# A change to a kernel

A Trainium2 kernel in raw Bass. Each change is traced through the code before it is run; then its result is given, and at the end why.

## The inputs

From the reference program:

~~~python
D_MODEL = 1024
BATCH = 1
SEQ = 512
DEPTH = 1
DEC_BATCH = 1
DEC_SEQ = 1024
PAST_LEN = 128
H_RET = 8
DK_RET = 64
DV_RET = 64
RET_CHUNK = 128
H_MLA = 4
MLA_Q_RANK = 256
MLA_KV_RANK = 128
MLA_NOPE = 128
MLA_ROPE = 64
MLA_V = 128
Q_BLOCK = 128
ROPE_BASE = 10000.0
D_MIX = H_RET * DV_RET + H_MLA * MLA_V
D_IN = 2 * H_RET * DK_RET + 2 * H_RET * DV_RET + MLA_Q_RANK + MLA_KV_RANK + MLA_ROPE
N_GROUPS = 4
EXPERTS_PER_GROUP = 8
N_EXPERTS = N_GROUPS * EXPERTS_PER_GROUP
TOP_K = 2
D_EXPERT = 512
MOE_BLOCK = 128
EPS = 1e-6
kernel_name = 'hymba_retnet_mla_hmoe_encoder'
_drawn_inputs = setup_inputs
def setup_inputs(seed: int = 0) -> dict:
    key = jax.random.key(seed)
    ks = jax.random.split(key, 20)
    f32 = jnp.float32
    nrm = lambda k, shape, scale: jax.random.normal(k, shape, f32) * scale
    base_decay = -(5.0 + jnp.arange(H_RET, dtype=f32)) * math.log(2.0)
    return {
        'x_prompt': nrm(ks[0], (BATCH, SEQ, D_MODEL), 1.0),
        'x_sample': nrm(ks[1], (DEC_BATCH, DEC_SEQ, D_MODEL), 1.0),
        'g_mix': 1.0 + nrm(ks[2], (DEPTH, D_MODEL), 0.01),
        'w_in': nrm(ks[3], (DEPTH, D_MODEL, D_IN), D_MODEL ** -0.5),
        'ret_log_decay': base_decay[None, None, :] + nrm(ks[4], (DEPTH, 2, H_RET), 0.1),
        'ret_gn_g': 1.0 + nrm(ks[5], (DEPTH, H_RET * DV_RET), 0.01),
        'mla_q_norm_g': 1.0 + nrm(ks[6], (DEPTH, MLA_Q_RANK), 0.01),
        'w_q_up': nrm(ks[7], (DEPTH, MLA_Q_RANK, H_MLA * (MLA_NOPE + MLA_ROPE)), MLA_Q_RANK ** -0.5),
        'mla_kv_norm_g': 1.0 + nrm(ks[8], (DEPTH, MLA_KV_RANK), 0.01),
        'w_kv_up': nrm(ks[9], (DEPTH, MLA_KV_RANK, H_MLA * (MLA_NOPE + MLA_V)), MLA_KV_RANK ** -0.5),
        'w_out': nrm(ks[10], (DEPTH, D_MIX, D_MODEL), D_MIX ** -0.5),
        'g_ffn': 1.0 + nrm(ks[11], (DEPTH, D_MODEL), 0.01),
        'w_router_group': nrm(ks[12], (DEPTH, D_MODEL, N_GROUPS), D_MODEL ** -0.5),
        'w_router_expert': nrm(ks[13], (DEPTH, D_MODEL, N_EXPERTS), D_MODEL ** -0.5),
        'w_exp_gate': nrm(ks[14], (DEPTH, N_EXPERTS, D_MODEL, D_EXPERT), D_MODEL ** -0.5),
        'w_exp_up': nrm(ks[15], (DEPTH, N_EXPERTS, D_MODEL, D_EXPERT), D_MODEL ** -0.5),
        'w_exp_down': nrm(ks[16], (DEPTH, N_EXPERTS, D_EXPERT, D_MODEL), D_EXPERT ** -0.5),
        'g_final': 1.0 + nrm(ks[17], (D_MODEL,), 0.01),
    }
def setup_inputs(seed=0):
    import zlib
    import numpy as np
    out = dict(_drawn_inputs(seed))
    spreads = {}
    factors = {'g_mix': 3.03,
     'ret_gn_g': 5.763,
     'mla_q_norm_g': 8.0,
     'mla_kv_norm_g': 7.256,
     'g_ffn': 3.097,
     'g_final': 5.744}
    for name, (base, spread) in spreads.items():
        noise = np.random.default_rng([zlib.crc32(name.encode()), seed]).standard_normal(out[name].shape)
        drawn = base * np.exp(spread * noise) if base else spread * noise
        out[name] = __import__('jax').numpy.asarray(drawn.astype(out[name].dtype))
    for name, factor in factors.items():
        out[name] = (out[name] * factor).astype(out[name].dtype)
    return out
~~~

## The kernel

This version passes the check below. Parts that the changes do not touch are left out, as marked.

~~~python
from contextlib import ExitStack
import numpy as np
import concourse.bass as bass
from concourse import mybir
F32 = mybir.dt.float32
F32R = mybir.dt.float32r
BF16 = mybir.dt.bfloat16
I32 = mybir.dt.int32
U32 = mybir.dt.uint32
ALU = mybir.AluOpType
ACT = mybir.ActivationFunctionType
AX = mybir.AxisListType
P = 128
D = 1024
KD = D // P
SEQS = ((0, 4), (4, 8))
TILES = 12
TOK = TILES * P
HR, DR = 8, 64
RW = HR * DR
HM, NOPE, ROPE, VD = 4, 128, 64, 128
# ... lines 22 to 27 left out
W_QN, W_KT, W_VT, W_QR, W_CAT = 0, 1024, 1536, 2048, 2560
class Steps:
    def __init__(self, eng, sem, per):
        self.eng, self.sem, self.per, self.base, self.n = eng, sem, per, 0, 0
# ... lines 32 to 44 left out
    for half in (0, 1):
        body(0, half, False)
    with eng.Fori(1, tiles // 2 - 1) as r:
        for half in (0, 1):
            body(r, half, False)
    for half in (0, 1):
# ... lines 51 to 53 left out
def three_passes(pe, out, st_hi, st_lo, mv_hi, mv_lo, first, last):
    pe.matmul(out, st_hi, mv_hi, start=first, stop=False)
    pe.matmul(out, st_hi, mv_lo, start=False, stop=False)
    return pe.matmul(out, st_lo, mv_hi, start=False, stop=last)
def phase_sems(nc, ctx):
    sems = []
    def clear():
        nc.clear_and_free_semaphores(sems)
        nc.all_engine_barrier()
    ctx.callback(clear)
    return sems
def phase_sem(nc, sems, name):
    sems.append(nc.alloc_semaphore(name))
    return sems[-1]
SPACE_WORDS = 36504
class Space:
    KEYS, WORK, Q_HI, Q_LO, VALUES = 0, 8192, 12288, 17920, 14336
    ST, PARTS, TABS, KV, TURNED_HI, TURNED_LO = 14336, 18944, 19968, 23040, 25088, 29184
    ROPE, IDENT, ABSORB, SMALL = 33280, 34816, 34944, 36480
    def __init__(self, nc, base, shared, acc):
        self.nc, self.base, self.shared, self.acc = nc, base, shared, acc
        self.absorb, self.ident = self.words("absorb", Space.ABSORB, W_VT), self.words("ident", Space.IDENT, P)
        self.rope = self.words("rope", Space.ROPE, TILES * 2 * DR).rearrange("p (t a d) -> p t a d", t=TILES, a=2)
    def words(self, name, first, count, dt=F32):
        return self.nc.alloc_sbuf_tensor_at(name, [P, count], dt, offset=self.base + 4 * first)[:, :]
    def rounded(self, name, first, count):
        return self.words(name, first, count, F32R)
    def bank(self, i, count=1):
        return self.acc[:, 512 * i:512 * (i + count)]
def phase_project(nc, block, sems, space, lat, x_all, x_turned_all, w_in, g_mix, g_q, g_kv, rope, ident_d, log_decay, gn_g, dist_d, index_d, span_d,
                  mid, mixT, w_cat):
    shared, absorb, ident = space.shared, space.absorb, space.ident
    with ExitStack() as ctx:
        def sem(name):
            return phase_sem(nc, sems, "a_" + name)
        words, rounded = space.words, space.rounded
# ... lines 90 to 117 left out
        ssq, root, rstd = (small.add([P, N]) for _ in range(3))
# ... lines 119 to 134 left out
        bank = [space.bank(i) for i in range(8)]
# ... lines 136 to 149 left out
        s_sq, s_root, s_rstd = sem("sq"), sem("root"), sem("rstd")
# ... lines 151 to 157 left out
        s_ps, s_sc, s_o, s_osq, s_var, s_ort, s_rs, s_nrm = (
# ... lines 159 to 179 left out
        s_rst = lat.s_rst
# ... lines 181 to 287 left out
        def turn_last(pe):
# ... lines 289 to 292 left out
        def take_last(act):
# ... lines 294 to 296 left out
        def bank_of_turned(pe):
            pe.wait_ge(s_rtev, N - 1)
        def bank_of_outputs(pe):
            pe.wait_ge(s_rtev, N)
        @block.tensor
        def _(pe):
            def project(g, n, out, ks):
                w = COLS[g][1]
                for k in ks:
                    if n == (0 if g in (V, K) else N):
                        pe.wait_ge(s_wlo, g * KD + k + 1)
                    rows = slice(k * P, (k + 1) * P)
                    ins = three_passes(pe, out[:, 0:w], xT_hi[:, n % 2, rows], xT_lo[:, n % 2, rows],
                                       w_hi[:, SLOT[g], k, 0:w], w_lo[SLOT[g]][:, k, 0:w], k == 0, k == KD - 1)
                return ins
# ... lines 312 to 327 left out
            def scores(t):
# ... lines 329 to 334 left out
                for pair in range(HR // 2):
                    cols = slice(pair * P, (pair + 1) * P)
                    for odd in range(2):
                        rows = slice(odd * DR, (odd + 1) * DR)
# ... lines 339 to 437 left out
        def _(act):
# ... lines 439 to 445 left out
            def split_w(m):
                k, _, hi, _, raw = piece(m)
# ... lines 448 to 604 left out
        def _(dve):
# ... lines 606 to 609 left out
            def split_w(m):
                k, _, hi, lo, raw = piece(m)
# ... lines 612 to 662 left out
            def scan(t, part):
# ... lines 664 to 666 left out
                for i in due:
                    _, rows, a, b = scan_steps[i]
# ... lines 669 to 827 left out
OUT_HI = ((15, 18), (16, 19), (11, 3), (0, 1), (2, 4), (14, 17), (26, 27), (10, 30))
OUT_LO = ((21, 24), (22, 25), (13, 8), (5, 6), (7, 9), (20, 23), (29, 28), (12, 31))
def out_piece(shared, table, k, c):
    first = table[k][c] * 512
    return shared[:, first:first + 512]
SCALE = float(NOPE + ROPE) ** -0.5
class Latent:
    def __init__(self, nc, space, mid, w_cat, sem):
        self.nc, self.mid, self.w_cat = nc, mid, w_cat
        shared, words, rounded = space.shared, space.words, space.rounded
        self.absorb, self.w_raw = space.absorb, words("c_w_raw", Space.WORK, W_CAT - W_VT)
        self.w_hi, self.w_lo = shared[:, 0:W_CAT], shared[:, W_CAT:2 * W_CAT]
        self.cq_hi, self.cq_lo = (shared[:, n:n + 2 * TOK].rearrange("p (k s) -> p k s", k=2) for n in (7168, 10240))
        self.key_hi, self.key_lo = (rounded(("c_key_hi", "c_key_lo")[i], Space.KEYS + 2 * TOK * i, 2 * TOK).rearrange("p (k s) -> p k s", k=2)
                                    for i in range(2))
        self.stage = [words(f"c_late{i}", Space.KEYS + 4 * TOK + 512 * i, 512) for i in range(3)]
        self.s_absorb, self.s_w, self.s_whi, self.s_wlo = sem("absorb"), sem("w"), sem("whi"), sem("wlo")
        self.s_ct = [sem(f"ct{i}") for i in range(3)]
        self.s_chi, self.s_clo, self.s_zero = sem("chi"), sem("clo"), sem("zero")
        self.s_cst, self.s_rst = sem("cst"), sem("rst")
    def load_weights(self, sp):
        sp.dma_start(self.w_raw, self.w_cat[:, W_VT:W_CAT]).then_inc(self.s_w, 16)
    def load_tile(self, sp, t):
        sp.wait_ge(self.s_cst, 16 * (t + 1))
        if t >= 3:
            sp.wait_ge(self.s_clo, t - 2)
        sp.dma_start(self.stage[t % 3], self.mid[t][:, M_CT:M_CT + 512]).then_inc(self.s_ct[t % 3], 16)
    def upper_absorb(self, act):
        act.wait_ge(self.s_absorb, 16)
        self.nc.scalar.copy(self.w_hi[:, 0:W_VT], self.absorb).then_inc(self.s_whi, 1)
# ... lines 858 to 862 left out
    def lower_absorb(self, dve):
        dve.wait_ge(self.s_whi, 1)
        self.nc.vector.tensor_tensor(self.w_lo[:, 0:W_VT], self.absorb, self.w_hi[:, 0:W_VT].bitcast(F32),
                                     ALU.subtract).then_inc(self.s_wlo, 1)
    def lower_rest(self, dve):
# ... lines 868 to 871 left out
        self.nc.vector.scalar_tensor_tensor(out=self.w_lo[:, W_QR:W_CAT], in0=self.w_raw[:, 512:1024], scalar=SCALE,
                                            in1=self.w_hi[:, W_QR:W_CAT].bitcast(F32), op0=ALU.mult,
                                            op1=ALU.subtract).then_inc(self.s_wlo, 1)
    def upper_tile(self, act, t):
        act.wait_ge(self.s_ct[t % 3], 16 * (t // 3 + 1))
        cols = slice(t * P, (t + 1) * P)
        x3 = self.stage[t % 3].rearrange("p (k i) -> p k i", k=4)
        self.nc.scalar.copy(self.cq_hi[:, :, cols], x3[:, 0:2, :])
        self.nc.scalar.copy(self.key_hi[:, :, cols], x3[:, 2:4, :]).then_inc(self.s_chi, 1)
    def lower_tile(self, pool, t):
        pool.wait_ge(self.s_chi, t + 1)
        cols = slice(t * P, (t + 1) * P)
        x3 = self.stage[t % 3].rearrange("p (k i) -> p k i", k=4)
        self.nc.gpsimd.tensor_tensor(self.cq_lo[:, :, cols], x3[:, 0:2, :], self.cq_hi[:, :, cols].bitcast(F32),
                                     ALU.subtract)
        self.nc.gpsimd.tensor_tensor(self.key_lo[:, 0, cols], x3[:, 2, :], self.key_hi[:, 0, cols].bitcast(F32),
# ... lines 888 to 894 stand in the diff
        shared, words, rounded = space.shared, space.words, space.rounded
        ident = space.ident
        angles = space.rope
        work = words("c_work", Space.WORK, 4096)
        w_hi, w_lo, absorb, w_raw = lat.w_hi, lat.w_lo, lat.absorb, lat.w_raw
        m_hi, m_lo = shared[:, 5120:6144], shared[:, 6144:7168]
        cq_hi, cq_lo, key_hi, key_lo = lat.cq_hi, lat.cq_lo, lat.key_hi, lat.key_lo
        v_hi, v_lo = (rounded(("c_v_hi", "c_v_lo")[i], Space.VALUES + TOK * i, TOK).rearrange("p (t d) -> p t d", t=TILES) for i in range(2))
        q_hi, q_lo = (rounded(name, first, 2048).rearrange("p (g s) -> p g s", g=4)
                      for name, first in (("c_q_hi", Space.Q_HI), ("c_q_lo", Space.Q_LO)))
        qr = [shared[:, 13312:16384].rearrange("p (h s) -> p h s", h=2),
# ... lines 906 to 916 left out
        ps = [space.bank(0, 2), space.bank(2, 2)]
        pt, pz, po = space.bank(4, 2), space.bank(6), space.bank(7)
        side = [ps[0][:, 512:1024], ps[1][:, 512:1024]]
        s_oraw = [sem(f"oraw{i}") for i in range(2)]
        s_ohi, s_olo = sem("ohi"), sem("olo")
        s_whi, s_wlo, s_clo, s_zero = lat.s_whi, lat.s_wlo, lat.s_clo, lat.s_zero
        s_m, s_mhi, s_mlo = sem("m"), sem("mhi"), sem("mlo")
        s_v, s_vhi, s_vlo = sem("v"), sem("vhi"), sem("vlo")
        s_q, s_qhi, s_qlo = sem("q"), sem("qhi"), sem("qlo")
        s_r, s_turn, s_rot, s_rhi, s_rlo = sem("r"), sem("turn"), sem("rot"), sem("rhi"), sem("rlo")
        s_a, s_aev = sem("a"), sem("aev")
# ... lines 928 to 934 stand in the diff
        NU = len(units)
        halves = [SEQS[s][1] // 4 for s, _, _, _ in units]
        done = [sum(halves[:u]) for u in range(NU + 1)]
# ... lines 938 to 944 left out
        weighed = [sum(2 if s else 1 for s, _, _ in groups[:g]) for g in range(NG_ + 1)]
# ... lines 946 to 960 left out
        def _(sp):
            def load_out(i):
                if i < 2:
                    sp.wait_ge(s_rot, 6)
                    sp.wait_ge(s_a, 12)
                else:
                    sp.wait_ge(s_olo, i - 1)
                first = RW + i * P if i < HM else (i - HM) * P
                sp.dma_start(o_raw[i % 2], w_out[first:first + P, :]).then_inc(s_oraw[i % 2], 16)
            def keep_out(g):
                _, h, b = groups[g]
                sp.wait_ge(s_oev, g + 1)
                sp.dma_start(mixT.rearrange("t p (e i) -> e p t i", e=8)[4 + h][:, 4 * b:4 * b + 4, :],
                             oT[g % 2].rearrange("p (t i) -> p t i", t=4)).then_inc(s_ost[g % 2], 16)
            for t in range(3, TILES):
                lat.load_tile(sp, t)
# ... lines 977 to 979 left out
            load_out(1)
            keep_out(2)
            load_out(2)
# ... lines 983 to 988 stand in the diff
            keep_out(7)
            keep_out(8)
            load_out(5)
# ... lines 992 to 1008 stand in the diff
                if i == 2:
                    pe.wait_ge(s_aev, 11)
                elif i == 3 or i == 5:
# ... lines 1012 to 1015 left out
                for j in range(4):
                    c0 = (4 * b + j) * P
                    ins = pe.transpose(v_bank(i)[:, j * P:(j + 1) * P], src[:, 0, c0:c0 + P].bitcast(F32), ident[:])
                ins.then_inc(s_v, 1)
            def queries(g):
                _, h, b = groups[g]
                pe.wait_ge(s_mlo, h // 2 + 1)
                pe.wait_ge(s_clo, 4 * b + 4)
# ... lines 1024 to 1029 left out
                elif g >= 6:
                    pe.wait_ge(s_flo, g - 5)
# ... lines 1032 to 1037 left out
            def rotary(n):
                pe.wait_ge(s_wlo, 2)
                pe.wait_ge(s_clo, 2 * n + 2)
# ... lines 1041 to 1055 left out
            def turn(n):
                pe.wait_ge(s_rlo, n + 1)
                if n == 0:
                    pe.wait_ge(s_mlo, 2)
# ... lines 1060 to 1071 left out
            def fold(h, c):
                pe.wait_ge(s_olo, h + 1)
                if h == 0 and c == 0:
                    pe.wait_ge(s_vlo, 3)
                elif h == 3 and c == 1:
                    pe.wait_ge(s_flo, 7)
                else:
                    pe.wait_ge(s_qlo, 2 * h + c + 6)
                rows = slice(W_VT + h * P, W_VT + (h + 1) * P)
# ... lines 1081 to 1083 left out
            def scores(u):
# ... lines 1085 to 1091 left out
                pe.wait_ge(s_clo, first + tiles)
# ... lines 1093 to 1101 left out
                ins.then_inc(s_s, 1)
# ... lines 1103 to 1113 left out
            def weigh(g, part):
                s, h, b = groups[g]
                at = slot(g, 0)
                first, tiles = SEQS[s]
                pe.wait_ge(s_plo, done[4 * g + 4])
                if g:
                    pe.wait_ge(s_oev, g)
# ... lines 1121 to 1126 left out
                ins.then_inc(s_o, 1)
            def weigh_last(pair):
                first, tiles = SEQS[groups[NG_ - 1][0]]
                pe.wait_ge(s_plo, done[NU - 2 + 2 * pair])
                pe.wait_ge(s_oev, NG_ - 1)
# ... lines 1132 to 1135 left out
                ins.then_inc(s_o, 1)
# ... lines 1137 to 1179 left out
            for u in range(NU):
# ... lines 1181 to 1184 left out
                if u > 4 * HM and u % 4 == 0:
                    weigh(u // 4 - 1, 0)
                prepare(u)
                transposes(u, slice(0, 1))
                if u > 4 * HM and u % 4 == 0:
                    aside(u + 1)
                    weigh(u // 4 - 1, 1)
# ... lines 1192 to 1199 stand in the diff
            def take_m(c):
                act.wait_ge(s_m, c + 1)
                nc.scalar.activation(m_hi[:, c * 512:(c + 1) * 512], pt[:, c * 512:(c + 1) * 512], ACT.Copy,
                                     scale=SCALE).then_inc(s_mhi, 1)
            def take_values(b):
                act.wait_ge(s_v, 2 * b + 1)
                nc.scalar.copy(v_hi[:, 4 * b:4 * b + 4, :].rearrange("p t d -> p (t d)"),
                               v_bank(2 * b)[:]).then_inc(s_vhi, 1)
            def take_queries(g):
                act.wait_ge(s_q, g + 1)
                if g >= 4:
                    act.wait_ge(s_s, 4 * (g - 3))
                nc.scalar.copy(q_hi[:, g % 4, :], q_bank(g)).then_inc(s_qhi, 1)
            def rot_hi(n):
                act.wait_ge(s_rot, n + 1)
# ... lines 1215 to 1222 left out
            def split_out(h):
# ... lines 1224 to 1228 left out
                nc.scalar.copy(w_hi[:, 0:1024], o_raw[h % 2]).then_inc(s_ohi, 1)
            def split_mix(k):
                act.wait_ge(s_oraw[k % 2], 16 * (k // 2 + 3))
                act.wait_ge(s_q, 11 if k == 0 else 12)
                if k >= 2:
                    act.wait_ge(s_f, 8)
                for c in range(2):
                    ins = nc.scalar.copy(out_piece(shared, OUT_HI, k, c), o_raw[k % 2][:, c * 512:(c + 1) * 512])
                ins.then_inc(s_ohi, 1)
            def take_fold(h, c):
                act.wait_ge(s_f, 2 * h + c + 1)
                act.wait_ge(s_rot, 6)
                act.wait_ge(s_s, (0, 0, 24, 32)[h])
                nc.scalar.copy(out_piece(shared, OUT_HI, HM + h, c), pz[:]).then_inc(s_fhi, 1)
# ... lines 1243 to 1252 left out
            def take_hi(u, part):
                g, j = u // 4, u % 4
                for i, c in list(enumerate(banks(u)))[part]:
                    act.wait_ge(s_pt, done[u] + i + 1)
                    if slot_read(g):
                        act.wait_ge(s_o, slot_read(g) - (1 if g > HM and i == 0 else 0))
                    at = slot(g, i)
# ... lines 1260 to 1262 left out
            def take_out(g):
                act.wait_ge(s_o, weighed[g + 1])
                if g >= 2:
                    act.wait_ge(s_ost[g % 2], 16 * (g // 2))
                nc.scalar.copy(oT[g % 2], po[:]).then_inc(s_oev, 1)
            def prepare(u):
# ... lines 1269 to 1290 left out
                elif u in (12, 14):
                    take_values(u // 2 - 5)
                if u == 14:
# ... lines 1294 to 1299 stand in the diff
                elif u in (40, 44):
                    split_mix(u // 4 - 10)
            def aside(u):
# ... lines 1303 to 1331 left out
            for u in range(NU):
                if u + 1 < NU:
# ... lines 1334 to 1336 left out
                take_hi(u, slice(0, 1))
                if u > 4 * HM and u % 4 == 0:
                    aside(u + 1)
                    between(u)
                if u >= 4 and u % 4 == 0:
# ... lines 1342 to 1348 stand in the diff
            def take_m(c):
                cols = slice(c * 512, (c + 1) * 512)
                dve.wait_ge(s_mhi, c + 1)
                nc.vector.scalar_tensor_tensor(out=m_lo[:, cols], in0=pt[:, cols], scalar=SCALE,
                                               in1=m_hi[:, cols].bitcast(F32), op0=ALU.mult,
                                               op1=ALU.subtract).then_inc(s_mlo, 1)
# ... lines 1355 to 1358 left out
            def take_queries(g):
                dve.wait_ge(s_qhi, g + 1)
                nc.vector.tensor_tensor(q_lo[:, g % 4, :], q_bank(g), q_hi[:, g % 4, :].bitcast(F32),
                                        ALU.subtract).then_inc(s_qlo, 1)
            def rotate(n):
# ... lines 1364 to 1368 left out
                if n:
                    dve.wait_ge(s_rot, n)
# ... lines 1371 to 1379 left out
                nc.vector.tensor_tensor(rot[:, n % 2, :, :, DR:2 * DR], part1, part2, ALU.add).then_inc(s_rot, 1)
            def rot_lo(n):
                dve.wait_ge(s_rhi, n + 1)
                hi, lo = (rot[:, n % 2, :, :, a * DR:(a + 1) * DR] for a in range(2))
                nc.vector.tensor_tensor(lo, lo, hi, ALU.subtract).then_inc(s_rlo, 1)
            def split_out(h):
                dve.wait_ge(s_ohi, h + 1)
                nc.vector.tensor_tensor(w_lo[:, 0:1024], o_raw[h % 2], w_hi[:, 0:1024].bitcast(F32),
                                        ALU.subtract).then_inc(s_olo, 1)
            def split_mix(k):
                dve.wait_ge(s_ohi, HM + k + 1)
                for c in range(2):
                    ins = nc.vector.tensor_tensor(out_piece(shared, OUT_LO, k, c), o_raw[k % 2][:, c * 512:(c + 1) * 512],
                                                  out_piece(shared, OUT_HI, k, c).bitcast(F32), ALU.subtract)
                ins.then_inc(s_olo, 1)
            def take_fold(h, c):
                dve.wait_ge(s_fhi, 2 * h + c + 1)
                nc.vector.tensor_tensor(out_piece(shared, OUT_LO, HM + h, c), pz[:],
                                        out_piece(shared, OUT_HI, HM + h, c).bitcast(F32), ALU.subtract).then_inc(s_flo, 1)
            def peak(u):
                S = SEQS[units[u][0]][1] * P
                dve.wait_ge(s_s, u + 1)
# ... lines 1402 to 1413 left out
            def take_lo(u):
                j = u % 4
                if u == 4:
                    dve.wait_ge(lat.s_rst, 16 * TILES)
                for i, c in enumerate(banks(u)):
# ... lines 1419 to 1421 left out
                    at = slot(u // 4, i)
                    nc.vector.tensor_tensor(pT3_lo[:, at:at + 4, j * P:(j + 1) * P],
                                            pt[:, c * 512:(c + 1) * 512].rearrange("p (k i) -> p k i", k=4),
                                            pT3_hi[:, at:at + 4, j * P:(j + 1) * P].bitcast(F32),
                                            ALU.subtract).then_inc(s_plo, 1)
# ... lines 1427 to 1469 left out
            dve.wait_ge(lat.s_cst, 16 * TILES)
            peak(0)
            peak(1)
            for u in range(NU):
                normalize(u)
                if u:
                    take_lo(u - 1)
                if u + 2 < NU:
# ... lines 1478 to 1485 stand in the diff
MORE = 2 * ROWS // (P + 1)
AHEAD = 5
EARLY = 3
# ... lines 1489 to 1491 left out
def raw_span(j):
    return slice(2048 * (j % 2), 2048 * (j % 2 + 1))
KB = 1024
SHARED_WORDS, SPLIT_WORDS, PLAIN_WORDS = 16384, 11264, 25536
class Map:
    def __init__(self, arena, start):
        self.arena, self.next = arena, start
    def at(self, shape, dt, offset):
        count = 1
        for n in shape[1:]:
            count *= n
        words = count * (2 if dt == BF16 else 4) // 4
        view = self.arena[0:shape[0], offset // 4:offset // 4 + words]
        if dt not in (F32, F32R):
            view = view.bitcast(dt)
        if len(shape) == 3:
            return view.rearrange("p (a b) -> p a b", a=shape[1])
        if len(shape) == 4:
            return view.rearrange("p (a b c) -> p a b c", a=shape[1], b=shape[2])
        return view
    def add(self, shape, dt=F32):
# ... lines 1513 to 1518 left out
class Experts:
    def __init__(self, shared, split, plain, even_lo, odd_gate, odd_rest, x_late, sem):
        self.x_late = x_late
        halves = Map(split, 32 * KB)
        self.w_hi = [shared[:, m * 4096:(m + 1) * 4096] for m in range(3)]
        self.w_lo = [[even_lo[:, m * 4096:(m + 1) * 4096] for m in range(3)],
                     [shared[:, 12288:16384], split[:, 0:4096], split[:, 4096:8192]]]
        self.xT_hi, self.xT_lo = halves.add([P, D], F32R), halves.add([P, D], F32R)
        self.hT_hi, self.hT_lo = halves.add([P, FE], F32R), halves.add([P, FE], F32R)
        place = Map(plain, 84 * KB)
        self.raw = [[place.at([P, 4096], F32, 16 * m * KB) for m in range(3)],
                    [odd_gate, odd_rest[:, 0:4096], odd_rest[:, 4096:8192]]]
        self.y_sb = [place.at([P, D], F32, (48 + 4 * i) * KB) for i in range(2)]
        self.xg = [place.at([P, D], F32, (56 + 4 * i) * KB) for i in range(2)]
        self.act_g, self.h_sb = place.at([P, FE], F32, 80 * KB), place.at([P, FE], F32, 82 * KB)
        sb = place.add
        self.ident = sb([P, P])
        self.g_row, self.eps = sb([P, D]), sb([P, 1])
        self.lists = sb([P, NE, 2], I32)
        self.late, self.mid = ([sb([P, 2], I32) for _ in range(2)] for _ in range(2))
        self.code = [sb([P, 1], I32) for _ in range(2)]
        self.gate = [sb([P, 1]) for _ in range(2)]
        self.ssq, self.root, self.rstd = (sb([P, TILES + 3]) for _ in range(3))
        self.spare = sb([P, 1], I32)
        self.blocks = sb([1, 2, NBLK], I32)
        self.n_pairs = sb([1, 2], I32)
        self.first = sb([P, 1], I32)
        self.end = place.next
        self.s_raw = [[sem(f"raw{half}_{m}") for m in range(3)] for half in range(2)]
        self.s_whi = [sem(f"whi{m}") for m in range(3)]
        self.s_wlo = [sem(f"wlo{m}") for m in range(3)]
        self.s_gate, self.s_up, self.s_y = sem("gate"), sem("up"), sem("y")
        self.s_pairs, self.s_first = sem("pairs"), sem("first")
# ... lines 1552 to 1555 left out
    def upper(self, eng, m, r, half):
        eng.wait_ge(self.s_raw[half][m], 16 * (r + 1))
        eng.wait_ge(self.used(m), 2 * r + half)
        eng.copy(self.w_hi[m], self.raw[half][m][:, 0:4096]).then_inc(self.s_whi[m], 1)
    def lower(self, eng, m, r, half):
# ... lines 1561 to 1567 stand in the diff
            return phase_sem(nc, sems, "d_" + name)
        halves, place = Map(split, 0), Map(plain, ex.end)
        sb = place.add
# ... lines 1571 to 1577 stand in the diff
        uses = place.at([P, MORE + AHEAD, NE], F32, 68 * KB)
        ident, g_row = ex.ident, ex.g_row
        route = sb([P, 2 * NE + 2 * P])
        e_id, e_grp = route[:, 0:NE], route[:, NE:2 * NE]
        before, ones = route[:, 2 * NE:2 * NE + P], route[:, 2 * NE + P:]
        ex.ones = ones
        w_r, g_col = sb([P, KD, NG + NE]), sb([P, KD])
        eps = sb([P, 1])
        junk = sb([P, D], BF16)
        ssq, root, rstd = sb([P, 1]), sb([P, 1]), sb([P, 1])
# ... lines 1588 to 1602 left out
        many_i, many, incl = sb([P, NE], I32), sb([P, NE]), sb([P, NE])
        step_no = sb([P, MORE + AHEAD])
        who, gone, base = (sb([P, MORE + AHEAD]) for _ in range(3))
        po = [acc[:, 1024 * i:1024 * (i + 1)] for i in range(2)]
# ... lines 1607 to 1615 stand in the diff
        s_steps, s_wr, s_match, s_matched = sem("steps"), sem("wr"), sem("match"), sem("matched")
# ... lines 1617 to 1624 stand in the diff
            sp.dma_start(w_r[:, :, 0:NG], w_rg.rearrange("(p k) e -> p k e", k=KD)).then_inc(s_const, 16)
            sp.dma_start(w_r[:, :, NG:], w_re.rearrange("(p k) e -> p k e", k=KD)).then_inc(s_const, 16)
            sp.dma_start(blocks[:].rearrange("p a n -> p (a n)"), blocks_d).then_inc(s_const, 16)
            sp.dma_start(g_col[:], g_ffn.rearrange("(p k) -> p k", k=KD)).then_inc(s_const, 16)
            for t in range(TILES):
# ... lines 1630 to 1640 stand in the diff
                    ex.load(sp, w_exp, 1, 2, 1)
            sp.wait_ge(s_po, TILES)
            for m in range(2):
                ex.load(sp, w_exp, 1, m, 1)
        @block.gpsimd
        def _(pool):
# ... lines 1647 to 1663 left out
            def tile(r, half, last):
                t = 2 * r + half
                pool.wait_ge(s_x2, t + 1)
                settle_waits(pool, s_tick)
                pool.dma_start(x_mid[t], x2[:, half, :]).then_inc(s_keep[half], 16)
                pool.wait_ge(s_h, t + 1)
# ... lines 1670 to 1693 left out
        @block.tensor
        def _(pe):
            def project(t, half, b, ks):
                if b == 0 and 0 in ks:
                    pe.wait_ge(s_mlo, t + 1)
                    pe.wait_ge(s_x2, t - 1 if not isinstance(t, int) else max(0, t - 1))
                for k in ks:
                    rows = slice(k * P, (k + 1) * P)
                    ins = three_passes(pe, po[half][:, b * 512:(b + 1) * 512], mT_hi[:, half, rows],
                                       mT_lo[:, half, rows], out_piece(shared, OUT_HI, k, b),
# ... lines 1704 to 1711 stand in the diff
                pe.matmul(pp[:, 0:NE], before, hot[:, 2, :], start=True, stop=False)
                pe.matmul(pp[:, 0:NE], ones, seen[:], start=False, stop=True).then_inc(s_pp, 1)
            def match_places(t):
                pe.wait_ge(s_match, t + 1)
                pe.matmul(pp[:, 64:65], match[:], row_id[:], start=True, stop=True).then_inc(s_matched, 1)
            def tile(r, half, last):
                t = 2 * r + half
                if not last:
                    project(t + 1, 1 - half, 0, range(KD))
                if not (isinstance(t, int) and t == 0):
                    place_in_queue(t - 1)
                pe.wait_ge(s_x2, t + 1)
# ... lines 1724 to 1743 left out
                if not (isinstance(t, int) and t == 0):
# ... lines 1745 to 1749 left out
            pe.wait_ge(ex.s_first, 1)
            pe.matmul(pp[:, 0:NE], ones, seen[:], start=True, stop=True).then_inc(s_count, 1)
        @block.scalar
        def _(act):
# ... lines 1754 to 1761 stand in the diff
                for b in range(2):
                    act.wait_ge(s_ht, 2 * t + b + 1)
                    act.wait_ge(s_r, t)
                    nc.scalar.copy(hT[:, b * 512:(b + 1) * 512], pt[:, b * 512:(b + 1) * 512]).then_inc(s_htev, 1)
            def tile(r, half, last):
                t = 2 * r + half
                act.wait_ge(s_x2, t + 1)
                act.wait_ge(s_rstd, t)
                nc.scalar.activation(junk[:], x2[:, half, :], ACT.Square, accum_out=ssq[:]).then_inc(s_sq, 1)
                if last:
                    take_turned(t)
                act.wait_ge(s_sq, t + 1)
                nc.scalar.activation(root[:], ssq[:], ACT.Sqrt, bias=eps[:], scale=1.0 / D).then_inc(s_root, 1)
                if not (isinstance(r, int) and r == TILES // 2 - 1):
                    split(t + 2, r + 1, half)
# ... lines 1777 to 1781 left out
            act.wait_ge(s_po, TILES)
            for m in range(2):
                ex.upper(nc.scalar, m, 0, 0)
        @block.vector
# ... lines 1786 to 1794 stand in the diff
            nc.vector.memset(g8[:], -NEVER)
# ... lines 1796 to 1802 stand in the diff
                queue_steps.begin(t)
                dve.wait_ge(s_pp, t + 1)
                queue_steps.chain(nc.vector.tensor_copy(mine[:], pp[:, 0:NE]))
                if isinstance(t, int) and t == 0:
# ... lines 1807 to 1821 left out
                if last:
                    dve.wait_ge(s_matched, TILES)
                    nc.vector.tensor_tensor(ex.first[:], found[:], pp[:, 64:65], ALU.add).then_inc(ex.s_first, 1)
# ... lines 1825 to 1837 left out
            def tile(r, half, last):
                t = 2 * r + half
                steps.begin(t)
# ... lines 1841 to 1847 stand in the diff
                nc.vector.reciprocal(rstd[:], root[:]).then_inc(s_rstd, 1)
                dve.wait_ge(s_rstd, t + 1)
                nc.vector.scalar_tensor_tensor(out=h_sb[:, half, :], in0=x2[:, half, :], scalar=rstd[:, 0:1],
                                               in1=g_row[:], op0=ALU.mult, op1=ALU.mult).then_inc(s_h, 1)
                if not (isinstance(r, int) and r == TILES // 2 - 1):
                    split(t + 2, half)
                dve.wait_ge(s_r, t + 1)
                steps.chain(nc.vector.tensor_scalar(g8[:, 0:NG], pr[:, 0:NG], rstd[:, 0:1], None, ALU.mult))
# ... lines 1856 to 1876 left out
                nc.vector.tensor_tensor(odds[:, NG:], e8[:, 1:2], e8[:, 0:1], ALU.subtract).then_inc(s_odds, 1)
# ... lines 1878 to 1881 left out
        def count_blocks(dve):
# ... lines 1883 to 1902 left out
            nc.vector.tensor_scalar(n_pairs[:, 1:2], many_i[0:1, 0:1], float(-NE // 2), None, ALU.add).then_inc(ex.s_pairs, 1)
        return s_h, count_blocks, enter_last, entered
def phase_experts(nc, block, sems, split, plain, acc, ex, w_exp, h_rows, table, s_tick, x_mid, g_final, out, s_normed, count_blocks,
                  enter_last, entered):
    KF = FE // P
    with ExitStack() as ctx:
        def sem(name):
            return phase_sem(nc, sems, "e_" + name)
        ident, w_hi, w_lo, raw = ex.ident, ex.w_hi, ex.w_lo, ex.raw
# ... lines 1912 to 1914 left out
        ssq, root, rstd = ex.ssq, ex.root, ex.rstd
# ... lines 1916 to 1918 left out
        py, px = acc[:, 0:1024], acc[:, 2048:3072]
# ... lines 1920 to 1926 left out
        s_silu, s_h, s_ht, s_hhi, s_hlo = (sem(n) for n in ("silu", "h", "ht", "hhi", "hlo"))
# ... lines 1928 to 1930 left out
        s_sq, s_root, s_rstd, s_out, s_kept = (sem(n) for n in ("sq", "root", "rstd", "out", "kept"))
# ... lines 1932 to 1942 left out
        def each_block(eng, body):
            for half in range(2):
                body(0, half, False)
            eng.wait_ge(ex.s_pairs, 1)
# ... lines 1947 to 2093 left out
        def _(pe):
# ... lines 2095 to 2099 left out
            def take_in(m, acc, n, half):
                for k in range(KD):
                    if k == 0:
                        pe.wait_ge(s_wlo[m], n + 1)
                    rows, cols = slice(k * P, (k + 1) * P), slice(k * FE, (k + 1) * FE)
# ... lines 2105 to 2107 left out
            def give_out(n, half, ks):
# ... lines 2109 to 2112 left out
                for k in ks:
                    if k == 0:
                        pe.wait_ge(s_wlo[2], n + 1)
                    for b in range(2):
                        rows, cols = slice(k * P, (k + 1) * P), slice(k * D + b * 512, k * D + (b + 1) * 512)
# ... lines 2118 to 2164 left out
        def _(act):
            def split(j, r, half):
                ex.upper(nc.scalar, j, r, half)
# ... lines 2168 to 2224 left out
        def _(dve):
            def split(j, r, half):
                ex.lower(nc.vector, j, r, half)
# ... lines 2228 to 2272 left out
            def scale(i, rows):
                one = slice(i, i + 1)
                dve.wait_ge(s_root, i + 1)
                nc.vector.reciprocal(rstd[:, one], root[:, one]).then_inc(s_rstd, 1)
                dve.wait_ge(s_rstd, i + 1)
                nc.vector.scalar_tensor_tensor(out=rows, in0=rows, scalar=rstd[:, one], in1=g_row[:],
                                               op0=ALU.mult, op1=ALU.mult).then_inc(s_out, 1)
            for i, t in enumerate(order):
                if i == EARLY:
# ... lines 2282 to 2287 left out
                    nc.vector.tensor_scalar(diag, ident[:], id_b, None, ALU.mult).then_inc(s_diag, 1)
# ... lines 2289 to 2330 left out
def latent_weights(w_q_up, w_kv_up):
    q = w_q_up.reshape(QRANK, HM, NOPE + ROPE)
    kv = w_kv_up.reshape(KVRANK, HM, NOPE + VD)
    return np.concatenate([q[:, :, :NOPE].transpose(2, 1, 0).reshape(NOPE, HM * QRANK),
                           kv[:, :, :NOPE].transpose(2, 1, 0).reshape(NOPE, HM * KVRANK),
                           kv[:, :, NOPE:].transpose(2, 1, 0).reshape(VD, HM * KVRANK),
                           q[:, :, NOPE:].reshape(2, P, HM * ROPE).transpose(1, 0, 2).reshape(P, 2 * HM * ROPE)], 1)
def build(nc, d, out):
# ... lines 2339 to 2341 left out
    mixT = scratch("mixT", (TILES, P, D))
    x_mid = scratch("x_mid", (TILES, P, D))
    h_rows = scratch("h_rows", (ROWS, D))
    table = scratch("table", (NE * ROWS, 2), I32)
    with ExitStack() as ctx:
# ... lines 2347 to 2365 stand in the diff
        plain = ctx.enter_context(nc.sbuf_tensor("plain", [P, PLAIN_WORDS], F32))
        even_lo = nc.alloc_sbuf_tensor_at("even_lo", [P, 12288], F32R, offset=plain_base)
        odd_gate = nc.alloc_sbuf_tensor_at("odd_gate", [P, 4096], F32, offset=shared_base + 4 * 12288)
        odd_rest = nc.alloc_sbuf_tensor_at("odd_rest", [P, 8192], F32, offset=split_base)
        x_late = nc.alloc_sbuf_tensor_at("x_late", [P, 4 * D], F32, offset=shared_base)
        ex = Experts(shared, split, plain, even_lo, odd_gate, odd_rest, x_late, lambda name: phase_sem(nc, sems, "e_" + name))
# ... lines 2372 to 2378 stand in the diff
def kernel(**inputs):
    import concourse.bacc as _bacc
    from concourse.bass_utils import run_bass_kernel_spmd as _run
    nc = _bacc.Bacc("TRN2", target_bir_lowering=False, num_devices=1)
    x = np.concatenate([np.asarray(inputs["x_prompt"])[0], np.asarray(inputs["x_sample"])[0]], 0)
    turned = x.reshape(TILES, P, P, KD).transpose(0, 2, 3, 1).reshape(TILES, P, D)
    arrays = {"x": x.reshape(TILES, P, D), "x_turned": turned, "g_final": inputs["g_final"], **tables()}
# ... lines 2386 to 2396 left out
~~~

## The check

Each version is built for the chip and then run in the instruction-level simulator with its race detector on. The run must end, and the outputs must be finite and agree with the reference within bounds. A version can fail by a data race, a semaphore race, a deadlock, NaN or inf, wrong values, a read of memory that it has not written, or a refusal by the build. The simulator fills memory that was never written with NaN and refuses most reads of bytes that still belong to an earlier tile.

## Change 1, to the kernel above

~~~diff
--- before.py
+++ after.py
@@ -888,7 +888,14 @@
                                      ALU.subtract)
         self.nc.gpsimd.tensor_tensor(self.key_lo[0:DR, 1, cols], x3[0:DR, 3, :],
                                      self.key_hi[0:DR, 1, cols].bitcast(F32), ALU.subtract).then_inc(self.s_clo, 1)
-def phase_latent(nc, block, sems, space, lat, w_out, mixT, turn_last, take_last, bank_of_turned, bank_of_outputs):
+class Ahead:
+    def __init__(self, space, sem):
+        self.mx = [space.words("f_mx0", Space.ROPE, D), space.words("f_mx1", Space.TABS, D)]
+        self.xr = space.words("f_xr", Space.KEYS + 4 * TOK, D)
+        self.hi, self.lo = space.rounded("f_hi", Space.Q_HI, D), space.rounded("f_lo", Space.Q_LO, D)
+        self.s_in, self.s_xr, self.s_ost = ([sem(f"{n}{i}") for i in range(2)] for n in ("in", "xr", "ost"))
+        self.s_mhi, self.s_mlo = sem("mhi"), sem("mlo")
+def phase_latent(nc, block, sems, space, lat, ahead, x_all, w_out, mixT, turn_last, take_last, bank_of_turned, bank_of_outputs):
     with ExitStack() as ctx:
         def sem(name):
             return phase_sem(nc, sems, "c_" + name)
@@ -928,7 +935,7 @@
         s_f, s_fhi, s_flo = sem("f"), sem("fhi"), sem("flo")
         s_s, s_peak, s_exp, s_share, s_pn = sem("s"), sem("peak"), sem("exp"), sem("share"), sem("pn")
         s_pt, s_phi, s_plo = sem("pt"), sem("phi"), sem("plo")
-        s_o, s_oev, s_ost = sem("o"), sem("oev"), [sem("ost0"), sem("ost1")]
+        s_o, s_oev, s_ost = sem("o"), sem("oev"), ahead.s_ost
         groups = [(0, h, 0) for h in range(HM)] + [(1, h, b) for h in range(HM) for b in (1, 2)]
         NG_ = len(groups)
         units = [(s, h, b, j) for s, h, b in groups for j in range(4)]
@@ -983,6 +990,13 @@
             keep_out(3)
             keep_out(4)
             load_out(3)
+            for i in range(2):
+                sp.wait_ge(s_ost[i], 32)
+            sp.wait_ge(lat.s_rst, 16 * TILES)
+            sp.wait_ge(s_rot, 6)
+            sp.dma_start(ahead.mx[0], mixT[0]).then_inc(ahead.s_in[0], 16)
+            sp.wait_ge(s_clo, TILES)
+            sp.dma_start(ahead.xr, x_all[0]).then_inc(ahead.s_xr[0], 16)
             keep_out(5)
             keep_out(6)
             load_out(4)
@@ -992,17 +1006,32 @@
             load_out(6)
             keep_out(9)
             load_out(7)
+            sp.wait_ge(s_s, 40)
+            sp.dma_start(ahead.mx[1], mixT[1]).then_inc(ahead.s_in[1], 16)
             keep_out(10)
             keep_out(11)
-            sp.wait_ge(s_ost[0], 16 * NG_ // 2)
-            sp.wait_ge(s_ost[1], 16 * NG_ // 2)
         @block.gpsimd
         def _(pool):
             for t in range(5, TILES):
                 lat.lower_tile(pool, t)
             pool.wait_ge(lat.s_rst, 16 * TILES)
+            pool.wait_ge(s_s, 40)
+            pool.wait_ge(ahead.s_in[0], 16)
+            nc.gpsimd.tensor_copy(ahead.hi, ahead.mx[0]).then_inc(ahead.s_mhi, 1)
+            pool.wait_ge(ahead.s_mhi, 1)
+            nc.gpsimd.tensor_tensor(ahead.lo, ahead.mx[0], ahead.hi.bitcast(F32), ALU.subtract).then_inc(ahead.s_mlo, 1)
         @block.tensor
         def _(pe):
+            def mix_first(ks):
+                for k in ks:
+                    if k == HM:
+                        pe.wait_ge(ahead.s_mlo, 1)
+                        pe.wait_ge(s_flo, 8)
+                    elif k < HM:
+                        pe.wait_ge(s_olo, HM + k + 1)
+                    rows = slice(k * P, (k + 1) * P)
+                    three_passes(pe, pz[:], ahead.hi[:, rows], ahead.lo[:, rows], out_piece(shared, OUT_HI, k, 0),
+                                 out_piece(shared, OUT_LO, k, 0), k == HM, k == HM - 1)
             def values(i):
                 b, low = i // 2, i % 2
                 pe.wait_ge(s_clo, 4 * b + 4)
@@ -1192,8 +1221,11 @@
                 transposes(u, slice(1, 2))
                 if 4 <= u <= 4 * HM and u % 4 == 0:
                     weigh(u // 4 - 1, 0)
-                if u == NU - 2:
+                if u == NU - 3:
+                    mix_first((4, 5, 6, 7, 0, 1))
+                elif u == NU - 2:
                     weigh_last(0)
+            mix_first((2, 3))
             weigh_last(1)
         @block.scalar
         def _(act):
@@ -1294,6 +1326,7 @@
                     split_out(0)
                 elif u == NU - 2:
                     split_mix(2)
+                    split_mix(3)
             def between(u):
                 if u in (20, 28, 36):
                     split_out(u // 8 - 1)
@@ -1342,7 +1375,6 @@
                     take_out(u // 4 - 1)
                 take_hi(u, slice(1, 2))
                 prepare(u)
-            split_mix(3)
             take_out(NG_ - 1)
         @block.vector
         def _(dve):
@@ -1478,8 +1510,8 @@
                     peak(u + 2)
                 prepare(u)
             split_mix(2)
+            split_mix(3)
             take_lo(NU - 1)
-            split_mix(3)
 NE, NG, EPG = 32, 4, 8
 FE = 512
 ROWS = TILES * P
@@ -1561,7 +1593,7 @@
         eng.wait_ge(self.s_whi[m], 2 * r + half + 1)
         eng.tensor_tensor(self.w_lo[half][m], self.raw[half][m][:, 0:4096], self.w_hi[m].bitcast(F32),
                           ALU.subtract).then_inc(self.s_wlo[m], 1)
-def phase_mix(nc, block, sems, shared, split, plain, acc, ex, mixT, x_all, g_ffn, w_rg, w_re, ident_d, route_d, blocks_d, x_mid,
+def phase_mix(nc, block, sems, shared, split, plain, acc, ex, ahead, mixT, x_all, g_ffn, w_rg, w_re, ident_d, route_d, blocks_d, x_mid,
               h_rows, table, s_tick, s_tock, w_exp):
     with ExitStack() as ctx:
         def sem(name):
@@ -1571,7 +1603,11 @@
         blocks, n_pairs = ex.blocks, ex.n_pairs
         mT_hi, mT_lo = halves.at([P, 2, D], F32R, 0), halves.at([P, 2, D], F32R, 8 * KB)
         x2, h_sb = place.at([P, 2, D], F32, 48 * KB), place.at([P, 2, D], F32, 56 * KB)
-        mx, xr = place.at([P, 2, D], F32, 64 * KB), place.at([P, 2, D], F32, 72 * KB)
+        mx_places, xr_places = place.at([P, 2, D], F32, 64 * KB), place.at([P, 2, D], F32, 72 * KB)
+        def mx(t, half):
+            return ahead.mx[1] if isinstance(t, int) and t == 1 else mx_places[:, half, :]
+        def xr(t, half):
+            return ahead.xr if isinstance(t, int) and t == 0 else xr_places[:, half, :]
         hT = place.at([P, D], F32, 80 * KB)
         empty = place.at([P, NE * ROWS // P * 2], I32, 56 * KB)
         upto = place.at([P, MORE + AHEAD, NE], F32, 64 * KB)
@@ -1607,9 +1643,8 @@
         pt = acc[:, 2048:3072]
         pr, pp = acc[:, 3072:3584], acc[:, 3584:4096]
         s_const, s_init, s_zero = sem("const"), sem("init"), sem("zero")
-        s_in, s_xr = ([sem(f"{n}{i}") for i in range(2)] for n in ("in", "xr"))
-        s_mhi, s_mlo, s_po, s_x2, s_sq, s_root, s_rstd, s_h = (
-            sem(n) for n in ("mhi", "mlo", "po", "x2", "sq", "root", "rstd", "h"))
+        s_in, s_xr, s_mhi, s_mlo = ahead.s_in, ahead.s_xr, ahead.s_mhi, ahead.s_mlo
+        s_po, s_x2, s_sq, s_root, s_rstd, s_h = (sem(n) for n in ("po", "x2", "sq", "root", "rstd", "h"))
         s_ht, s_htev, s_r, s_rev, s_hot, s_pp, s_spot = (sem(n) for n in ("ht", "htev", "r", "rev", "hot", "pp", "spot"))
         s_keep = [sem("keep0"), sem("keep1")]
         s_tab = [sem("tab0"), sem("tab1")]
@@ -1617,8 +1652,6 @@
         s_d, s_q, s_odds, s_part, s_count = sem("d"), sem("q"), sem("odds"), sem("part"), sem("count")
         @block.sync
         def _(sp):
-            sp.dma_start(mx[:, 0, :], mixT[0]).then_inc(s_in[0], 16)
-            sp.dma_start(xr[:, 0, :], x_all[0]).then_inc(s_xr[0], 16)
             sp.dma_start(ident[:], ident_d).then_inc(s_const, 16)
             sp.dma_start(route[:], route_d).then_inc(s_const, 16)
             sp.dma_start(g_row[:], g_ffn.partition_broadcast(P)).then_inc(s_const, 16)
@@ -1630,11 +1663,13 @@
                 half = t % 2
                 if t + 1 < TILES:
                     if t:
+                        if t == 1:
+                            for i in range(2):
+                                sp.wait_ge(ahead.s_ost[i], 96)
                         sp.wait_ge(s_mlo, t)
-                    sp.dma_start(mx[:, 1 - half, :], mixT[t + 1]).then_inc(s_in[1 - half], 16)
-                    if t:
+                        sp.dma_start(mx(t + 1, 1 - half), mixT[t + 1]).then_inc(s_in[1 - half], 16)
                         sp.wait_ge(s_x2, t)
-                    sp.dma_start(xr[:, 1 - half, :], x_all[t + 1]).then_inc(s_xr[1 - half], 16)
+                    sp.dma_start(xr(t + 1, 1 - half), x_all[t + 1]).then_inc(s_xr[1 - half], 16)
                 if t in (3, 5, 7):
                     ex.load(sp, w_exp, 0, (t - 3) // 2, 0)
                 elif t == 9:
@@ -1704,8 +1739,11 @@
                                        out_piece(shared, OUT_LO, k, b), k == 0, k == KD - 1)
                 if b == 1 and KD - 1 in ks:
                     ins.then_inc(s_po, 1)
-            for b in range(2):
-                project(0, 0, b, range(KD))
+            for k in range(KD):
+                rows = slice(k * P, (k + 1) * P)
+                ins = three_passes(pe, po[0][:, 512:1024], ahead.hi[:, rows], ahead.lo[:, rows],
+                                   out_piece(shared, OUT_HI, k, 1), out_piece(shared, OUT_LO, k, 1), k == 0, k == KD - 1)
+            ins.then_inc(s_po, 1)
             pe.wait_ge(s_const, 112)
             def place_in_queue(t):
                 pe.wait_ge(s_hot, t + 1)
@@ -1754,8 +1792,7 @@
             def split(t, r, half):
                 act.wait_ge(s_in[half], 16 * (r + 1))
                 act.wait_ge(s_po, t - 1 if not isinstance(t, int) else max(0, t - 1))
-                nc.scalar.copy(mT_hi[:, half, :], mx[:, half, :]).then_inc(s_mhi, 1)
-            split(0, 0, 0)
+                nc.scalar.copy(mT_hi[:, half, :], mx(t, half)).then_inc(s_mhi, 1)
             split(1, 0, 1)
             act.wait_ge(s_init, 1)
             def take_turned(t):
@@ -1786,9 +1823,9 @@
         def _(dve):
             def split(t, half):
                 dve.wait_ge(s_mhi, t + 1)
-                nc.vector.tensor_tensor(mT_lo[:, half, :], mx[:, half, :], mT_hi[:, half, :].bitcast(F32),
+                nc.vector.tensor_tensor(mT_lo[:, half, :], mx(t, half), mT_hi[:, half, :].bitcast(F32),
                                         ALU.subtract).then_inc(s_mlo, 1)
-            split(0, 0)
+            split(1, 1)
             dve.wait_ge(s_const, 112)
             nc.vector.tensor_tensor(w_r[:], w_r[:], g_col[:].unsqueeze(2).broadcast_to([P, KD, NG + NE]),
                                     ALU.mult).then_inc(s_wr, 1)
@@ -1796,7 +1833,6 @@
             nc.vector.memset(seen[:], 0.0)
             dve.wait_ge(s_init, 3)
             dve.wait_ge(s_tab[1], 16)
-            split(1, 1)
             steps = Steps(dve, s_d, 11)
             queue_steps = Steps(dve, s_q, 8)
             def queue(t, half, again, last=False):
@@ -1841,7 +1877,11 @@
                 dve.wait_ge(s_po, t + 1)
                 dve.wait_ge(s_xr[half], 16 * (r + 1))
                 dve.wait_ge(s_keep[half], 32 * r)
-                nc.vector.tensor_tensor(x2[:, half, :], po[half], xr[:, half, :], ALU.add).then_inc(s_x2, 1)
+                if isinstance(t, int) and t == 0:
+                    nc.vector.tensor_tensor(x2[:, 0, 0:512], pr[:], ahead.xr[:, 0:512], ALU.add)
+                    nc.vector.tensor_tensor(x2[:, 0, 512:D], po[0][:, 512:D], ahead.xr[:, 512:D], ALU.add).then_inc(s_x2, 1)
+                else:
+                    nc.vector.tensor_tensor(x2[:, half, :], po[half], xr(t, half), ALU.add).then_inc(s_x2, 1)
                 if not (isinstance(t, int) and t == 0):
                     queue(t - 1, 1 - half, not (isinstance(t, int) and t == 1))
                 dve.wait_ge(s_root, t + 1)
@@ -2347,19 +2387,21 @@
         s_tick, s_tock = (ctx.enter_context(nc.semaphore(n)) for n in ("tick", "tock"))
         shared_base = (nc.sbuf_base + 31) // 32 * 32
         shared = ctx.enter_context(nc.sbuf_tensor("shared", [P, SHARED_WORDS], F32R))
+        later = phase_sems(nc, ctx)
         with ExitStack() as first:
             sems = phase_sems(nc, first)
             base = (nc.sbuf_base + 31) // 32 * 32
             first.enter_context(nc.sbuf_tensor("space", [P, SPACE_WORDS + 16], F32))
             space = Space(nc, base, shared, first.enter_context(nc.psum_tensor("pa", [P, 4096], F32)))
             lat = Latent(nc, space, mid, d["w_cat"], lambda name: phase_sem(nc, sems, "c_" + name))
+            ahead = Ahead(space, lambda name: phase_sem(nc, later, "f_" + name))
             block = first.enter_context(nc.Block())
             rest = phase_project(nc, block, sems, space, lat, d["x"], d["x_turned"], d["w_in"], d["g_mix"], d["g_q"], d["g_kv"], d["rope"],
                                  d["ident"], d["log_decay"], d["gn_g"], d["dist"], d["index"], d["spans"], mid, mixT,
                                  d["w_cat"])
-            phase_latent(nc, block, sems, space, lat, d["w_out"], mixT, *rest)
+            phase_latent(nc, block, sems, space, lat, ahead, d["x"], d["w_out"], mixT, *rest)
         w_exp = [d[n].rearrange("e (p k) n -> e p (k n)", p=P) for n in ("w_gate", "w_up", "w_down")]
-        sems = phase_sems(nc, ctx)
+        sems = later
         split_base = (nc.sbuf_base + 31) // 32 * 32
         split = ctx.enter_context(nc.sbuf_tensor("split", [P, SPLIT_WORDS], F32R))
         plain_base = (nc.sbuf_base + 31) // 32 * 32
@@ -2372,7 +2414,7 @@
         acc = ctx.enter_context(nc.psum_tensor("acc", [P, 4096], F32))
         block = ctx.enter_context(nc.Block())
         s_normed, count_blocks, enter_last, entered = phase_mix(
-            nc, block, sems, shared, split, plain, acc, ex, mixT, d["x"], d["g_ffn"], d["w_rg"], d["w_re"], d["ident"],
+            nc, block, sems, shared, split, plain, acc, ex, ahead, mixT, d["x"], d["g_ffn"], d["w_rg"], d["w_re"], d["ident"],
             d["route"], d["blocks"], x_mid, h_rows.rearrange("(t p) n -> t p n", p=P), table, s_tick, s_tock, w_exp)
         phase_experts(nc, block, sems, split, plain, acc, ex, w_exp, h_rows, table, s_tick, x_mid, d["g_final"], out,
                       s_normed, count_blocks, enter_last, entered)
~~~

### Trace

**Step 1, hunks in order.**
1. New `Ahead`: `mx[0]` at `Space.ROPE`, `mx[1]` at `Space.TABS`, `xr` at `KEYS + 4 * TOK`, `hi`/`lo` at `Q_HI`/`Q_LO`, each 1024 words; semaphores `in`, `xr`, `ost` (two each), `mhi`, `mlo`.
2. `s_ost` becomes `ahead.s_ost`.
3. SP of the latent phase loads `mixT[0]`, `x_all[0]` and `mixT[1]`; the closing `s_ost` waits go.
4. Pool splits tile 0 into `hi`/`lo`; PE gains `mix_first` into `pz` (bank 6).
5. PE calls it at unit 45 and after the loop.
6. ACT and DVE move `split_mix(3)` earlier.
7. `phase_mix`: `mx`/`xr` become functions, tile-0 loads and splits go, SP waits `s_ost` 96 at t = 1, PE computes only columns 512:1024 of tile 0, DVE adds tile 0 in two halves, `split(1, 1)` moves up.
8. `build`: the second phase's semaphore list is created before the first phase.

**Step 2, places in the latent phase.**
`xr` covers words 6144..7168, which are `stage[0]` and `stage[1]`. Are those still read? SP waits `s_clo >= TILES`; each `lower_tile` increments on its last Pool instruction after `s_chi`, so ACT's and Pool's reads are over.

`hi` covers 12288..13312, which is `q_hi[:, 0:2, :]`; `lo` is the same half of `q_lo`. Slots 0 and 1 serve groups 0,4,8 and 1,5,9. The last, group 9, is units 36..39, and `pool.wait_ge(s_s, 40)` is after their scores. Groups 10 and 11 use slots 2 and 3. No overlap.

`mx[0]` covers 33280..34304 of the 1536-word rope table. `rotate` increments `s_rot` six times, and SP waits 6. The table's last printed use is over.

`mx[1]` covers 19968..20992. The tenant is in lines left out (the rest of `qr`). `take_fold` uses `s_s` 24 for pieces 26, 27 and 32 for piece 30, which fits `qr[0]` holding heads 0 and 1 in turn; a next head would be released by 40 scores, the value waited for. The address itself is unseen.

**Step 3, is `mixT[0]` complete when read?**
Tiles 0..3 come from groups 0..3. `s_ost[0] >= 32` needs groups 0 and 2; could group 4's partial increments stand in? `take_out(4)` itself waits `s_ost[0] >= 32` before `s_oev` 5 and `keep_out(4)`. `take_out(3)` likewise waits 16 on the other semaphore, and `keep_out(5)` is issued later. So each 32 means two whole transfers, as the Trainium skill's DMA page demands of a shared semaphore. The retention part is `s_rst >= 192`. `mixT[1]` follows in the same queue with the same facts.

**Step 4, Pool.**
`tensor_copy` to F32R, inc `s_mhi`; wait 1; subtract, inc `s_mlo`. SBUF operands only, and a wait stands between producer and consumer. F32R subtract results are already written by Pool in `lower_tile`. How a Pool copy rounds to F32R is something the Trainium skill does not say; a written output dtype is the same kind of conversion as there.

**Step 5, `pz` during accumulation.**
Order 4,5,6,7,0,1,2,3: start at k = 4, stop at k = 3, one group in bank 6. Do queries or folds use bank 6 later? `queries(g)` for g >= 6 waits `s_flo`; `fold(3, 0)` waits `s_qlo` 12, `fold(3, 1)` waits `s_flo` 7, and `mix_first` waits `s_flo` 8. Thus query 11 and both folds are evacuated first. Interleaved transposes use banks 4 and 5, `weigh_last` bank 7; a start there clears only its own bank.

**Step 6, deadlock.**
At unit 45 PE waits `s_mlo` 1, `s_flo` 8, `s_olo` 5 and 6. Pool needs `s_s` 40 and SP's load, which precedes `keep_out(5)`. `s_olo` 6 needs ACT's `split_mix(1)` at `between(44)` with `load_out(5)` after `keep_out(8)`, hence before. The DVE call for k = 0, 1 and the PE call of `fold(3, 1)` are in lines left out; nothing printed places them behind unit 45.

`split_mix(3)` on ACT at unit 46 waits `s_oraw[1] >= 64`: loads 1, 3, 5, 7. `load_out(7)` waits `s_olo` 6, after `keep_out(9)`, whose `take_out(9)` runs at unit 40. It also waits `s_f` 8, so pieces 0, 1 and 5, 6 (`w_hi`, `w_lo` heads) are no longer read by folds.

After the loop PE waits `s_olo` 7, 8. DVE does both splits before `take_lo(47)`, and ACT's copies were at unit 46. `weigh_last(1)` then gets its `s_plo`. No cycle.

**Step 7, bytes surviving into the second phase.**
`split` starts at the old `base`, `plain` 11264 words later. `hi` is plain 4..8 KiB and `lo` 26..30 KiB, within `raw[0][0]` and `raw[0][1]`; those loads start at SP t = 3, after `s_x2` 3, hence after tile 0's matmuls. `mx[1]` is plain 34..38 KiB, `raw[0][2]`, loaded at t = 7, after `s_mlo` 7. `xr` is split 24..28 KiB; `mT_hi`/`mT_lo` end at 16 KiB, Experts' halves begin at 32 KiB, and `odd_rest` is loaded late. `mx[0]` meets `g_row` (84.5..88.5 KiB), but Pool consumed it before PE finished the first phase.

Bank 6 is `pr = acc[:, 3072:3584]`, the same bank as `pz`. PE writes router results there only after `s_x2` 1.

**Step 8, removed `s_ost` waits.**
`keep_out(10)` and `(11)` may be in flight at the phase change, reading `oT`. DRAM is covered: t = 1 waits 96 = 6 × 16 on both before `mixT[2]`. Is `oT` overwritten sooner? Its address is in lines left out. Early writes of `phase_mix` hit split 0..16 KiB and plain 48 KiB upward; space words 7680..8192 and 17408..17920, for instance, would be untouched. This cannot be closed from print.

**Step 9, second-phase counts.**
`s_in[0]`: 16 from ahead, 32 with tile 2; `s_in[1]`: 16, then 32. `s_xr[0]` likewise; t = 0 loads `xr(1, 1)`. `s_mhi`: Pool 1, ACT `split(1)` 2, and DVE waits 2. `s_mlo` 2 follows, and `project(1)` waits 2. `s_po` gets one increment for tile 0, after all `pz` matmuls in PE order, so the DVE read of `pr` is ordered by it. `s_const` still counts seven DMAs, 112. `split(1, 1)` first on DVE needs only ACT's `split(1)`, which precedes ACT's `s_init` wait. Each half-add has one PSUM input; the second increments `s_x2`.

**Step 10, semaphores.**
`later` is not in the first phase's clear, so `s_in`, `s_xr`, `s_mlo`, `s_ost` survive. Eight new names are live there, replacing two; that total cannot be formed.

**Step 11, weighing.**
No printed line yields a fault. The riskiest new access is the late read of `oT` by the last two transfers, closed for DRAM by `sp.wait_ge(ahead.s_ost[i], 96)` and for SBUF only by an unseen address; a failure would most likely be a race there. The forecast is a pass.

Verdict before the run: it passes the check (chance of passing: 73 in 100).

### Result

The version read memory that it had not written, or went out of bounds.

~~~text
RuntimeError: Attempt to read data for psum tensor acc (id: 2) accessed memory that's potentially conflicting with
  - pa (line 2395, 
~~~

## Trying a fix

The message says that a read through PSUM tensor `acc` met bytes held by `pa`; id 2 belongs to `acc`, line 2395 to `pa`, and the rest is cut. In the first phase `mix_first` writes `pz[:]`, bank 6 of `pa`. In `phase_mix` no matmul refills that bank for tile 0: the new DVE line adds `pr[:]`, and `pr` is `acc[:, 3072:3584]`, words 6 * 512 onward. The address is right, but the bytes were written under the earlier allocation. That first half-add set off the fault; columns 512:1024 come through `acc` in both directions. A repair can give writer and reader one live PSUM tensor. Hoisting `acc` and handing it to `Space` does so without reading a released `pa`. The carried SBUF tiles already keep their `f_` tensors.

~~~diff
--- before.py
+++ after.py
@@ -2389,9 +2389,10 @@
         shared = ctx.enter_context(nc.sbuf_tensor("shared", [P, SHARED_WORDS], F32R))
         later = phase_sems(nc, ctx)
+        acc = ctx.enter_context(nc.psum_tensor("acc", [P, 4096], F32))
         with ExitStack() as first:
             sems = phase_sems(nc, first)
             base = (nc.sbuf_base + 31) // 32 * 32
             first.enter_context(nc.sbuf_tensor("space", [P, SPACE_WORDS + 16], F32))
-            space = Space(nc, base, shared, first.enter_context(nc.psum_tensor("pa", [P, 4096], F32)))
+            space = Space(nc, base, shared, acc)
             lat = Latent(nc, space, mid, d["w_cat"], lambda name: phase_sem(nc, sems, "c_" + name))
             ahead = Ahead(space, lambda name: phase_sem(nc, later, "f_" + name))
@@ -2412,5 +2413,4 @@
         x_late = nc.alloc_sbuf_tensor_at("x_late", [P, 4 * D], F32, offset=shared_base)
         ex = Experts(shared, split, plain, even_lo, odd_gate, odd_rest, x_late, lambda name: phase_sem(nc, sems, "e_" + name))
-        acc = ctx.enter_context(nc.psum_tensor("acc", [P, 4096], F32))
         block = ctx.enter_context(nc.Block())
         s_normed, count_blocks, enter_last, entered = phase_mix(
~~~

Both phases now name the same 4096 PSUM words, so bank 6 is written and read under one allocation, and the space total stays the same because `pa` is gone. The first phase's end barrier and `s_po` order the read. Stale reads across phases would no longer be refused by tensor, but the other printed reads follow fresh writes. What remains is a fault hidden behind this stop, most likely at `oT`, whose address is unseen. A pass is likely. Chance of passing: 82 in 100.

The patched version passed the check.

The run confirms that one PSUM tensor for both phases ends the refusal, and it met no race on `oT`; the patched version was not run on a chip. The bytes, instructions and semaphores stay as the change had them, so the patch quiets the check and keeps the whole change. It gives up the refusal of stale PSUM reads between the phases. "No matmul refills that bank for tile 0" holds only until the add: the router matmuls write `pr` after `s_x2` 1.

## Why change 1 failed

The rule comes from the stated check: most reads of bytes that still belong to an earlier tile are refused under a later one's name, whatever their address and order. Before the change the second phase computed both halves of tile 0 itself with `project(0, 0, b, range(KD))`, so the DVE add read what PE had written under the same tensor.

On a chip the sum would most likely be there: the Trainium skill's page on PSUM says that nothing resets the data within a process and that the bits belong to physical PSUM. Only the checker objects.

The trace in hindsight. Step 7 had the place in hand: "Bank 6 is `pr = acc[:, 3072:3584]`, the same bank as `pz`." It checked only when PE would overwrite the bank, and Step 9 closed the read on `s_po` order alone. Neither asked under which tensor the bytes were written. The printed code showed it: `pa` is allocated inside the `first` stack and `acc` afresh after it. The neighbouring operands showed the contrast, since `ahead.hi`, `ahead.lo` and `ahead.xr` keep the names under which they were written.

Step 11 named `oT` as the riskiest access, while the refused one was `pr`. Its sentence "No printed line yields a fault" was false, because the read through `pr` and both PSUM allocations are printed. The patched version passed with the late `oT` transfers left as they were.

To carry over. When a value is carried in PSUM or SBUF across a phase that reallocates the memory, check that the first reader uses the tensor that wrote it, as well as the same address and a semaphore order.
